# A change to a kernel

A Trainium2 kernel in raw Bass. Each change is traced through the code before it is run; then its result is given, and at the end why.

## The inputs

From the reference program:

~~~python
D_MODEL = 1024
BATCH = 1
SEQ = 256
DEPTH = 1
DEC_BATCH = 1
DEC_SEQ = 1024
PAST_LEN = 128
MIX_WIDTH = D_MODEL
ATTN_WIDTH = MIX_WIDTH // 2
FOURIER_WIDTH = MIX_WIDTH - ATTN_WIDTH
N_ATTN_HEADS = 4
ATTN_HEAD_V = ATTN_WIDTH // N_ATTN_HEADS
ATTN_HEAD_QK = ATTN_HEAD_V // 2
N_FOURIER_GROUPS = 4
FOURIER_GROUP = FOURIER_WIDTH // N_FOURIER_GROUPS
IN_PROJ_WIDTH = 3 * ATTN_WIDTH + FOURIER_WIDTH
Q_BLOCK = 128
PEER_HEADS = 8
PEER_N_KEYS = 128
PEER_N_EXPERTS = PEER_N_KEYS * PEER_N_KEYS
PEER_QUERY_DIM = 128
PEER_HALF = PEER_QUERY_DIM // 2
PEER_TOPK = 16
TOKEN_BLOCK = 128
LN_EPS = 1e-5
RMS_EPS = 1e-5
DEEPNORM_ALPHA = (2 * DEPTH) ** 0.25
DEEPNORM_BETA = (8 * DEPTH) ** -0.25
kernel_name = 'hybrid_diffattn_fnet_peer_encoder'
_drawn_inputs = setup_inputs
def setup_inputs(seed: int = 0) -> dict:
    key = jax.random.key(seed)
    ks = jax.random.split(key, 24)
    f32 = jnp.float32
    def nrm(k, shape, scale):
        return jax.random.normal(k, shape, f32) * scale
    col_scale = jnp.concatenate([jnp.ones((2 * ATTN_WIDTH,), f32),
                                 jnp.full((ATTN_WIDTH + FOURIER_WIDTH,), DEEPNORM_BETA, f32)])
    return {
        'x_prompt': nrm(ks[0], (BATCH, SEQ, D_MODEL), 1.0),
        'x_sample': nrm(ks[1], (DEC_BATCH, DEC_SEQ, D_MODEL), 1.0),
        'ln_in_g': 1.0 + nrm(ks[2], (D_MODEL,), 0.02),
        'ln_in_b': nrm(ks[3], (D_MODEL,), 0.02),
        'w_in': nrm(ks[4], (DEPTH, D_MODEL, IN_PROJ_WIDTH), D_MODEL ** -0.5) * col_scale,
        'lambda_q1': nrm(ks[5], (DEPTH, ATTN_HEAD_QK), 0.1),
        'lambda_k1': nrm(ks[6], (DEPTH, ATTN_HEAD_QK), 0.1),
        'lambda_q2': nrm(ks[7], (DEPTH, ATTN_HEAD_QK), 0.1),
        'lambda_k2': nrm(ks[8], (DEPTH, ATTN_HEAD_QK), 0.1),
        'subln_g': 1.0 + nrm(ks[9], (DEPTH, ATTN_HEAD_V), 0.02),
        'w_fourier': nrm(ks[10], (DEPTH, N_FOURIER_GROUPS, FOURIER_GROUP, FOURIER_GROUP),
                         FOURIER_GROUP ** -0.5 * DEEPNORM_BETA),
        'b_fourier': nrm(ks[11], (DEPTH, N_FOURIER_GROUPS, FOURIER_GROUP), 0.02),
        'w_out': nrm(ks[12], (DEPTH, MIX_WIDTH, D_MODEL), MIX_WIDTH ** -0.5 * DEEPNORM_BETA),
        'ln1_g': 1.0 + nrm(ks[13], (DEPTH, D_MODEL), 0.02),
        'ln1_b': nrm(ks[14], (DEPTH, D_MODEL), 0.02),
        'peer_wq': nrm(ks[15], (DEPTH, D_MODEL, PEER_HEADS * PEER_QUERY_DIM), D_MODEL ** -0.5),
        'peer_subkeys': nrm(ks[16], (DEPTH, PEER_HEADS, 2, PEER_N_KEYS, PEER_HALF), PEER_HALF ** -0.5),
        'peer_u': nrm(ks[17], (DEPTH, PEER_N_EXPERTS, D_MODEL), D_MODEL ** -0.5),
        'peer_v': nrm(ks[18], (DEPTH, PEER_N_EXPERTS, D_MODEL), DEEPNORM_BETA),
        'ln2_g': 1.0 + nrm(ks[19], (DEPTH, D_MODEL), 0.02),
        'ln2_b': nrm(ks[20], (DEPTH, D_MODEL), 0.02),
    }
def setup_inputs(seed=0):
    import zlib
    import numpy as np
    out = dict(_drawn_inputs(seed))
    spreads = {}
    factors = {}
    for name, (base, spread) in spreads.items():
        noise = np.random.default_rng([zlib.crc32(name.encode()), seed]).standard_normal(out[name].shape)
        drawn = base * np.exp(spread * noise) if base else spread * noise
        out[name] = __import__('jax').numpy.asarray(drawn.astype(out[name].dtype))
    for name, factor in factors.items():
        out[name] = (out[name] * factor).astype(out[name].dtype)
    return out
~~~

## The kernel

This version passes the check below. Parts that the changes do not touch are left out, as marked.

~~~python
from collections import namedtuple
from contextlib import ExitStack
import numpy as np
import concourse.bass as bass
from concourse import mybir
F32 = mybir.dt.float32
U32 = mybir.dt.uint32
F32R = mybir.dt.float32r
BF16 = mybir.dt.bfloat16
ALU = mybir.AluOpType
ACT = mybir.ActivationFunctionType
AX = mybir.AxisListType
P = 128
D = 1024
DC = D // P
S_PROMPT, S_SAMPLE = 256, 1024
NT = (S_PROMPT + S_SAMPLE) // P
T = NT * P
H = 4
HF = 4
DQK = 64
PH = 8
NK = 128
TOPK = 16
NSLOT = PH * TOPK
# ... lines 26 to 31 left out
NT_P = S_PROMPT // P
DIST_W = 2 * S_SAMPLE - P
RING = 8
NG_P, NG_S = 2, 3
NG = NG_P + NG_S
# ... lines 37 to 42 left out
assert FILL_BEFORE + ACTS_AT_UNIT * FILL_UNIT == NG_P * 128
ND = NT - NG
TD = ND * P
HN = TD // 2
ROUND = 4
# ... lines 48 to 53 stand in the diff
PIECES, GATES_A, GATES_B = 35, 25, 34
PIECES_AT = [7] * 5 + [0] + [6] * 5 + [5]
HELD_AT = [0, 6]
RING_1 = 5
PHASE_2 = (NH - 1) * 2 * NSLOT
assert NR == HALF_AT[-1] and sum(PIECES_AT) == NH * PIECES and len(PIECES_AT) <= NR
# ... lines 60 to 62 left out
ROWS = [(2, 3)] * (NT - NG)
LOOKED = [*range(NG, NT), NT_P]
SCORED = [*range(NT_P), *HELD, *LOOKED]
assert RING == RING_P and 2 * HN == TD and 2 * NSLOT % RING_P == 0
WIDE_A, NARROW_B = 4, 4
NCAND = WIDE_A * TOPK + (TOPK - WIDE_A) * NARROW_B
assert all(a < WIDE_A or b < NARROW_B for a in range(TOPK) for b in range(TOPK) if (a + 1) * (b + 1) <= TOPK)
NEG = -3.0e38
LAST = [*range(NT_P, NG), *(NG + t for t in (2, 3, 0, 1, 4))]
# ... lines 72 to 74 left out
Scratch = namedtuple("Scratch", "scur cand pick vals idf pabf iab eidf posu pshift pquot iu which")
def token_blocks():
# ... lines 77 to 83 stand in the diff
        def sb(name, at, cols, dt=F32):
            assert origin + 4 * (at + cols) <= nc.sbuf_usable_end
            return nc.alloc_sbuf_tensor_at(name, [P, cols], dt, offset=origin + 4 * at)
        def sem(name):
            return ctx.enter_context(nc.semaphore(name))
        BIG, XLN, QK, WB, GB, SM = 0, 20480, 30720, 40960, 49152, 51200
        big = sb("big", BIG, NT * 2 * D)
        xln = sb("xln", XLN, NT * D)
        qk = sb("qk", QK, DC * T)
        wbuf = sb("wbuf", WB, 8 * D)
        gb = sb("gb", GB, 2 * D)
        ident = sb("ident", SM, P)
        idx_sb = sb("idx_sb", SM + P, NG * P, U32)
        small = sb("small", SM + (NG + 1) * P, 1240)
        ah_sb, al_sb = sb("ah_sb", BIG, 4 * TD, F32R), sb("al_sb", BIG + 4 * TD, 4 * TD, F32R)
        peer_sb = sb("peer_sb", BIG + 8 * TD, 2 * D)
# ... lines 100 to 106 left out
        uh_sb = [sb(f"uh_sb{k}", a, D, F32R) for k, a in enumerate(u_at)]
        ul_sb = [sb(f"ul_sb{k}", a + D, D, F32R) for k, a in enumerate(u_at)]
        u_raw = [sb(f"u_raw{k}", a + D, D) for k, a in enumerate(u_at)]
# ... lines 110 to 116 left out
        xtb = [big[:, 0:2 * D].rearrange("p (c t) -> p c t", c=DC), big[:, 2 * D:10 * D].rearrange("p (c t) -> p c t", c=DC)]
# ... lines 118 to 190 left out
        def lookup_area(take, apart):
            scores = take(2 * PH * NK)
            room = take(PH * NCAND + NSLOT * TOPK // 2) if apart else scores[:, 0:PH * NCAND + NSLOT * TOPK // 2]
            return Scratch(
# ... lines 195 to 199 left out
                pabf=take(NSLOT).bitcast(BF16).rearrange("p (c s) -> p c s", c=2),
                iab=take(2 * NSLOT).rearrange("p (c s) -> p c s", c=2),
                eidf=room[:, 0:NSLOT],
                posu=take(NSLOT).bitcast(U32).rearrange("p (h k) -> p h k", h=PH),
                pshift=take(2 * NSLOT).bitcast(U32).rearrange("p (c s) -> p c s", c=2),
                pquot=take(2 * NSLOT).bitcast(BF16).rearrange("p (c s) -> p c s", c=4),
                iu=take(2 * PH * TOPK).bitcast(U32).rearrange("p (r k) -> p r k", r=2 * PH),
                which=take(TOPK * PH // 2).bitcast(BF16).rearrange("p (a h) -> p a h", a=TOPK))
        pre, look = lookup_area(wk, True), lookup_area(lk, False)
        iab = pre.iab
        hot = big[:, 10 * D:12 * D].rearrange("p (w b n) -> p w b n", w=2, b=8)
        slot_t = wk(3 * P).rearrange("p (w t) -> p w t", w=3)
        xq = wk(3 * NSLOT).bitcast(BF16).rearrange("p (q c s) -> p q c s", q=3, c=2)
# ... lines 213 to 219 stand in the diff
        idx = idx_sb[:, 0:NG * P].rearrange("p (t s) -> p t s", t=NG)
        fixed_p = [big[:, 0:D], big[:, D:2 * D], qk[:, 0:D], qk[:, D:2 * D]]
        ring_trunk = fixed_p + [xn[:, NT - KEPT + k, :] for k in range(KEPT)]
        ring_late = fixed_p + [big[:, (16 + k) * D:(17 + k) * D] for k in range(KEPT)]
        assert len(ring_trunk) == len(ring_late) == RING_P
        def row_p(n):
            return (ring_trunk if n < FILL_TRUNK else ring_late)[n % RING_P]
        act_p, coef_p, gact_p, gates_p = (big[:, 10 * D + 2 * k * NSLOT:10 * D + 2 * (k + 1) * NSLOT]
                                          .rearrange("p (t s) -> p t s", t=NG_P) for k in range(4))
        sum_p = big[:, 11 * D:12 * D]
        spread = [wbuf[:, :].rearrange("p (j t) -> p j t", j=NK), big[:, 0:8 * D].rearrange("p (j t) -> p j t", j=NK)]
        xh = xh_sb[:, :].rearrange("p (c t) -> p c t", c=DC)
        xl = xl_sb[:, :].rearrange("p (c t) -> p c t", c=DC)
        ah = ah_sb[:, :].rearrange("p (e t) -> p e t", e=ROUND)
        al = al_sb[:, :].rearrange("p (e t) -> p e t", e=ROUND)
        uh = [u[:, :].rearrange("p (c i) -> p c i", c=DC) for u in uh_sb]
        ul = [u[:, :].rearrange("p (c i) -> p c i", c=DC) for u in ul_sb]
        vh = vh_sb[:, :].rearrange("p (e d) -> p e d", e=ROUND)
        vl = vl_sb[:, :].rearrange("p (e d) -> p e d", e=ROUND)
        vr = v_raw[:, :].rearrange("p (e d) -> p e d", e=ROUND)
        g_in_two = [gate_sb[:, 0:TD], big[:, 8 * TD + 2 * D:9 * TD + 2 * D]]
        hid = [gate_sb[:, TD:2 * TD], gate_sb[:, 2 * TD:3 * TD]]
        act, coef, gact = (big[:, 9 * TD + 2 * D + k * NSLOT:9 * TD + 2 * D + (k + 1) * NSLOT] for k in range(3))
        assert 9 * TD + 2 * D + 3 * NSLOT <= 8 * D
        ring = [peer_sb[:, 0:D], xn[:, 0, :], xn[:, 1, :]] + [late_sb[:, k * D:(k + 1) * D] for k in range(5)]
# ... lines 245 to 252 stand in the diff
        acc = [twin[2], twin[3], twin[1], twin[0], twin[1]]
        assert len(acc) == ND
        act_psum = [t[:, :].rearrange("p (h n) -> p h n", h=2) for t in twin[:2]]
        def bank(n):
            return twin[n // 2][:, 512 * (n % 2):512 * (n % 2) + 512]
        def score_bank(t, c):
            return bank(4 * t + c if t < NT_P else (6 if t in (*HELD, *LOOKED[:2]) else 2) + c % 2)
        x_in = [sem(f"x_in{t}") for t in range(NT)]
        gain_in = [sem(f"gain_in{k}") for k in range(3)]
# ... lines 262 to 299 left out
        g_mm, g_ev = sem("g_mm"), sem("g_ev")
        g_out = [sem(f"g_out{m}") for m in range(2)]
# ... lines 302 to 307 stand in the diff
        vh_done, vl_done = sem("vh_done"), sem("vl_done")
        h_mm, hid_done = sem("h_mm"), sem("hid_done")
        gated, ah_done, al_done = sem("gated"), sem("ah_done"), sem("al_done")
# ... lines 311 to 317 left out
        merged_p = sem("merged_p")
# ... lines 319 to 322 left out
        y_done, y_out = sem("y_done"), sem("y_out")
        block = ctx.enter_context(nc.Block())
        turns, spent = [], [2 * NG_P * NSLOT // RING_P] * RING
        for n in range(2 * NG_S * NSLOT):
            k = n % (RING_1 if n < PHASE_2 else RING)
# ... lines 328 to 333 stand in the diff
            h = max(k for k in range(2 * NG_S) if HALF_AT[k] <= q)
# ... lines 335 to 341 stand in the diff
            looks = [("look", sum(pieces[:q]) + n) for n in range(pieces[q])]
            if q < HALF_AT[1] and HELD[0] == NT_P:
                return looks + slots
            both = sorted([((k + 0.5) / len(x), x[k]) for x in (slots, looks) for k in range(len(x))])
            return [what for _, what in both]
        def round_of(piece):
            return next(r for r in range(NR) if sum(PIECES_AT[:r + 1]) > piece)
        @block.sync
        def _(sp):
            w_in_v = w_in.rearrange("(c p) n -> p c n", p=P)
            w_out_v = w_out.rearrange("(c p) n -> p c n", p=P)
            wq_v = wq.rearrange("(c p) n -> p c n", p=P)
            def load_consts(b):
                cc, scn, wf, bf = four_c[b]
                sp.dma_start(cc, dft_chan[0]).then_inc(four_in, 16)
                sp.dma_start(scn, dft_chan[1]).then_inc(four_in, 16)
                sp.dma_start(wf, w_f.rearrange("g c e -> c g e")).then_inc(four_in, 16)
                sp.dma_start(bf, b_f.rearrange("g e -> e g"), allow_slow_non_contiguous=True).then_inc(four_in, 16)
            def load_gains(k, g, b):
                sp.dma_start(g_row, g.partition_broadcast(P)).then_inc(gain_in[k], 16)
                sp.dma_start(b_row, b.partition_broadcast(P)).then_inc(gain_in[k], 16)
# ... lines 363 to 372 left out
            for k in range(2):
                sp.dma_start(dft_p[:, k], dft_prompt[k].rearrange("(c p) s -> p c s", p=P)).then_inc(dft_in[k], 16)
            for a, v in enumerate((lq1, lk1, lq2, lk2)):
                sp.dma_start(lam4[:, a, :], v.partition_broadcast(P)).then_inc(lam_in, 16)
            sp.dma_start(sub_g, subln_g.partition_broadcast(P)).then_inc(lam_in, 16)
            sp.dma_start(w_out_p, w_out_v).then_inc(w_out_in, 16)
            sp.dma_start(sk_p, skt.rearrange("c d h n -> (c d) h n")).then_inc(sk_in, 16)
# ... lines 380 to 387 left out
            for k in range(KEPT):
                sp.dma_start(kept[k * P:(k + 1) * P, :], xn[:, NT - KEPT + k, :]).then_inc(kept_out, 16)
# ... lines 390 to 394 left out
            for n in (1, 2):
                for k in range(2):
# ... lines 397 to 400 left out
                    sp.dma_start(w2[:, k], dft_sample[k].rearrange("(c p) s -> p c s", p=P)[
# ... lines 402 to 411 left out
            for k in range(KEPT):
                sp.dma_start(xn[:, NT - KEPT + k, :], kept[k * P:(k + 1) * P, :]).then_inc(x_in[NT - KEPT + k], 16)
            sp.wait_ge(wo_mm, 2 * NT)
            for m in range(8):
                sp.dma_start(w8[:, m], wq_v[:, :, m * P:(m + 1) * P]).then_inc(block_in[m], 16)
# ... lines 417 to 427 stand in the diff
            g_by_i = gates.rearrange("j i t -> i j t")
            for m in range(2):
# ... lines 430 to 433 left out
            with sp.Fori(0, ND - 1) as i:
                for m in range(2):
# ... lines 436 to 445 stand in the diff
                sp.dma_start(g_in_two[c % 2], gates[c]).then_inc(g_in[c % 2], 16)
            def load_v(q, e):
                if q:
                    sp.wait_ge(y_mm, q * NA)
                sp.dma_start(vr[:, e, :], v_by_j[q * ROUND + e]).then_inc(v_in[e], 16)
            def load_held(k):
                if k:
# ... lines 453 to 458 stand in the diff
            store_gates(ND - 1, 1)
            sp.wait_ge(held_out, 16 * NH)
            load_held(0)
            for e in range(ROUND):
                load_v(0, e)
            sp.wait_ge(started, 1)
            load_u(2)
            sp.wait_ge(g_out[1], 16 * (ND + 1))
            for c in range(2):
                load_gates(c)
            for q in range(NR):
                for e in range(ROUND):
# ... lines 471 to 484 stand in the diff
                sp.wait_ge(y_done, NT_P + n + 1)
                sp.dma_start(out[t * P:(t + 1) * P, :], xn[:, t, :]).then_inc(y_out, 16)
            sp.wait_ge(y_out, 16 * NT)
        @block.gpsimd
        def _(pool):
# ... lines 490 to 504 left out
            for n in range(2 * NG_P * NSLOT):
# ... lines 506 to 524 left out
                pool.indirect_dma_start(row_p(n), None, (pu, pv)[v],
                                        bass.IndirectOffsetOnAxis(ap=idx[:, t, c:c + 1], axis=0))\
                    .then_inc(row_in_p[n % RING_P], 16)
            pool.wait_ge(o_norm, NT)
            pool.wait_ge(ot_ev, NT)
# ... lines 530 to 536 stand in the diff
                made[0] += 1
                ins.then_inc(tab_step, 1)
                pool.wait_ge(tab_step, made[0])
# ... lines 540 to 581 left out
            for n in range(2 * NG_S * NSLOT):
                g, v, c = n // (2 * NSLOT), n // NSLOT % 2, n % NSLOT
                k, before = turns[n]
                if v == 0 and c == 0:
                    pool.wait_ge(retrieved, NT - NG_S + g + 1)
# ... lines 587 to 599 left out
        def _(act_e):
            def evac(dst, src, func=ACT.Copy, **kw):
                return nc.scalar.activation(dst, src, func, **kw)
# ... lines 603 to 616 left out
            def take_vf(b):
                t0, nt = BATCHES[b]
                n = 2 * t0
                for m in range(2):
                    for t in range(t0, t0 + nt):
                        act_e.wait_ge(vf_mm, n + 1)
                        evac(vf[:, t, 512 * m:512 * m + 512], bank(n % 8)).then_inc(vf_ev, 1)
                        n += 1
            def take_fourier(b, blocks):
                bf, trig, zt = four_c[b][3], trigb[b], ztb[b]
                act_e.wait_ge(four_in, 64 * (b + 1))
                for n in blocks:
                    w, tok = (S_PROMPT, 0) if b == 0 else (512, 512 * (n - 1))
                    for j in range(2 * HF):
# ... lines 631 to 633 left out
                        evac(trig[:, j // HF, j % HF, 0:w], bank(j % 4)[:, 0:w]).then_inc(dft_ev, 1)
                    for g in range(HF):
# ... lines 636 to 639 left out
                        evac(zt[:, m % 2, 0:w], bank(4 + m % 2)[:, 0:w]).then_inc(z_ev, 1)
# ... lines 641 to 643 left out
            def take_output(v):
# ... lines 645 to 650 left out
                evac(vf[:, tq, 512 + h * P:512 + (h + 1) * P], o, scale=rinv[:, v % 2, 0:1]).then_inc(o_ev, 1)
            def attend(of):
                mine = [u for u, (_, b, _) in enumerate(units) if b == of]
                for u in mine:
# ... lines 655 to 669 left out
                    if u == mine[0] + ACTS_AT_UNIT:
                        act_e.wait_ge(acts_p, 1)
                        evac(gact_p, act_p, ACT.Gelu_apprx_tanh).then_inc(gacts_p, 1)
# ... lines 673 to 696 left out
            def load_scores(t, turn):
                if t:
                    act_e.wait_ge(sc_used, turn)
                for c in range(4):
                    act_e.wait_ge(sc_mm, 4 * place_of(t) + c + 1)
                    last = evac(pre.scur.rearrange("p r n -> p (r n)")[:, 512 * c:512 * c + 512], score_bank(t, c))
                    last.then_inc(sc_ev, 1)
                act_e.wait_ge(sc_ev, 4 * place_of(t) + 4)
                act_e.sem_inc(sc_cur, 1)
            def hold_scores(t):
                for c in range(4):
                    act_e.wait_ge(sc_mm, 4 * place_of(t) + c + 1)
                    evac(staged[t - HELD[0]][:, 512 * c:512 * c + 512], score_bank(t, c)).then_inc(sc_ev, 1)
            def gate_exps(turn):
                act_e.wait_ge(best_sub, turn + 1)
                flat = best.rearrange("p h k -> p (h k)")
                nc.scalar.activation(flat, flat, ACT.Exp).then_inc(gate_exp, 1)
# ... lines 714 to 729 left out
            for n in range(8, 24):
                m, a = divmod(n - 8, 2)
                take_qk(1, m, 512 * a, 512, n)
                if n == 8 + 3:
                    load_scores(1, 1)
                if n == 8 + 5:
                    gate_exps(0)
            gate_exps(1)
# ... lines 738 to 743 left out
            act_e.wait_ge(wo_mm, 2 * NT)
            for k in range(1, len(QUERY_BLOCKS)):
# ... lines 746 to 755 stand in the diff
                act_e.wait_ge(dist_mm, i * NB + b + 1)
                act_e.wait_ge(g_mm, i * NB + b + 1)
                nc.scalar.activation(hot[:, 1, 4 * (b % 2):4 * (b % 2) + GB_T, :].rearrange("p k n -> p (k n)"),
                                     bank(4 + b % 2), ACT.Relu, bias=iota_row[:, 1:2], scale=-1.0).then_inc(hot_j, 1)
            def hot_i_rows(i, b):
# ... lines 761 to 763 left out
                for k in range(at, GB_T):
                    t = GB_T * b + k
                    c = (k - at) * NK
                    last = nc.scalar.activation(hot[:, 0, 4 * (b % 2) + k, :], bank(b % 2)[:, c:c + NK], ACT.Relu,
# ... lines 768 to 776 left out
            def spread_tile(i, left):
# ... lines 778 to 782 left out
                evac(slot_t[:, 2, :], bank(0)[:, P:2 * P]).then_inc(turn_ev, 1)
                act_e.wait_ge(turn_ev, i + 1)
                for b in range(NB + 2):
                    if left > 1 and b == LOAD_AT:
                        load_scores(LOOKED[i + 2], NT_P + i + 2)
                    if left > 0 and b == EXP_AT:
                        gate_exps(NT_P + i + 1)
# ... lines 790 to 796 left out
            act_e.sem_inc(hid_done, 2)
# ... lines 798 to 800 left out
            for n in range(2 * ND):
                t, half = divmod(n, 2)
# ... lines 803 to 811 stand in the diff
            def load_x(g):
                evac(xcur, xn[:, NG_P + g, :]).then_inc(x_cur, 1)
# ... lines 814 to 820 stand in the diff
                         act_psum[c % 2][:, :, 0:HN], ACT.Gelu_apprx_tanh).then_inc(hid_done, 1)
                def gated_hi(e):
                    c = q * ROUND + e
                    act_e.wait_ge(gated, c + 1)
                    if q and e == 0:
# ... lines 826 to 833 stand in the diff
                    load_x(0)
                gated_hi(0)
                next_u(3)
                v_hi(q, 0)
                gelu(1)
                v_hi(q, 1)
                gated_hi(1)
                v_hi(q, 2)
                gelu(2)
                v_hi(q, 3)
                gated_hi(2)
                next_u(4)
                gelu(3)
                gated_hi(3)
                next_u(5)
                next_u(6)
                for k in range(NH):
                    if q == round_of(k * PIECES + GATES_A):
                        gate_exps(NT - NH + k)
                for g in range(NG_S):
                    if q == HALF_AT[2 * g + 1] - 1:
                        act_e.wait_ge(acts, g + 1)
                        evac(gact, act, ACT.Gelu_apprx_tanh).then_inc(gacts, 1)
                    if g and q == HALF_AT[2 * g] - 1:
                        act_e.wait_ge(merged, g)
                        load_x(g)
# ... lines 860 to 868 left out
        def _(pe):
# ... lines 870 to 936 left out
            def att_scores(u, first):
                h, b, qt = units[u]
                w_all = BATCHES[b][1] * P
                for c in range(2):
                    if not first:
                        pe.wait_ge(biased, 2 * (u - 1) + c + 1)
                    rows = slice(c * DQK, (c + 1) * DQK)
# ... lines 944 to 967 left out
            def attend(of):
                mine = [u for u, (_, b, _) in enumerate(units) if b == of]
# ... lines 970 to 996 left out
            def scores_of(t):
                b = int(t >= NT_P)
                a = t - BATCHES[b][0]
                for n in range(4):
                    c, h4 = divmod(n, 2)
                    if b:
                        pe.wait_ge(sc_ev, 4 * place_of(t) + n - 1)
                    rows = slice(c * DQK, (c + 1) * DQK)
                    for j in range(4):
                        h = 4 * h4 + j
                        last = nc.tensor.matmul(score_bank(t, n)[:, j * NK:(j + 1) * NK],
                                                qkb[b][rows, h, a * P:(a + 1) * P], skb[b][rows, h, :],
                                                start=True, stop=True)
                    last.then_inc(sc_mm, 1)
# ... lines 1011 to 1049 left out
            for t in range(NT_P):
                scores_of(t)
# ... lines 1052 to 1059 left out
            attend(1)
            project_out(1, wfull)
# ... lines 1062 to 1070 stand in the diff
                r, g = divmod(b, 8)
                at = ROWS[i][1]
                last = nc.tensor.matmul(bank(4 + b % 2), stack[:, r, 1, :], tab[:, g, :, :].rearrange("p k n -> p (k n)"),
                                        start=True, stop=True)
                if at < GB_T:
                    last = nc.tensor.matmul(bank(b % 2)[:, 0:(GB_T - at) * NK], stack[:, r, 0, :],
                                            tab[:, g, at:GB_T, :].rearrange("p k n -> p (k n)"), start=True, stop=True)
                last.then_inc(dist_mm, 1)
            for i in range(ND):
                pe.wait_ge(retrieved, NT_P + i + 1)
                if i:
                    pe.wait_ge(sc_ev, 4 * place_of(LOOKED[i + 1]) + 4)
# ... lines 1083 to 1094 left out
                for b in range(NB):
# ... lines 1096 to 1108 left out
                    if b == SCORES_AT and i + 2 < len(LOOKED):
                        scores_of(LOOKED[i + 2])
            for n in range(2 * ND):
# ... lines 1112 to 1116 left out
                for c in range(4):
                    j = 4 * half + c
                    last = nc.tensor.transpose(bank(n % 8)[:, c * P:(c + 1) * P], xn[:, NG + t, j * P:(j + 1) * P],
# ... lines 1120 to 1130 stand in the diff
                    for lhs, rhs in ((uh, xh), (uh, xl), (ul, xh)):
                        for h in range(2):
                            last = nc.tensor.matmul(
                                act_psum[e % 2][:, h, 0:HN], lhs[k_u][:, k, :], rhs[:, k, h * HN:(h + 1) * HN],
                                start=(k == 0 and rhs is xh and lhs is uh), stop=(k == DC - 1 and lhs is ul))
                last.then_inc(h_mm, 1)
            def sums(q, first, final):
                def part(t, e):
                    toks = slice(t * P, (t + 1) * P)
                    begins = e == 0 and (t >= WHOLE or first)
                    ends = e == ROUND - 1 and (t >= WHOLE or final)
# ... lines 1142 to 1147 left out
                def ready(e):
                    pe.wait_ge(ah_done, q * ROUND + (e + 1))
                    pe.wait_ge(al_done, q * ROUND + (e + 1))
                    pe.wait_ge(vh_done, q * ROUND + (e + 1))
                    pe.wait_ge(vl_done, q * ROUND + (e + 1))
                for t in range(WHOLE):
                    for e in range(ROUND - 1):
# ... lines 1155 to 1161 stand in the diff
                            ready(e)
                        last = part(t, e)
                    last.then_inc(y_mm, 1)
                for t in range(WHOLE):
                    last = part(t, ROUND - 1)
                    if final:
                        last.then_inc(y_mm, 1)
                pe.wait_ge(y_add, q * NA + (ND + 1))
# ... lines 1170 to 1183 stand in the diff
            def link(ins):
                done[0] += 1
# ... lines 1186 to 1191 left out
            def ln_apply(which, t0, t1, ready, k, gains, rows=(g_row, b_row)):
# ... lines 1193 to 1195 left out
                dve.wait_ge(gain_in[k], gains)
                for t in range(t0, t1):
                    r = xn[:, t, :]
                    link(nc.vector.scalar_tensor_tensor(out=r, in0=r, scalar=mv[:, t, 0:1], in1=rows[0],
# ... lines 1200 to 1207 left out
            def attend(of, between):
# ... lines 1209 to 1214 left out
                mine = [u for u, (_, b, _) in enumerate(units) if b == of]
                for u in mine:
# ... lines 1217 to 1219 left out
                    first = w - P - qt * P
# ... lines 1221 to 1237 left out
                dve.wait_ge(o_ev, 2 * (mine[-1] + 1))
# ... lines 1239 to 1265 left out
            def fill(count):
                for n in range(filled[0], min(filled[0] + count, 2 * NG_P * NSLOT)):
# ... lines 1268 to 1273 left out
                    else:
# ... lines 1275 to 1284 left out
                        if c == NSLOT - 1:
                            for m in (n - 1, n):
                                dve.wait_ge(row_used_p[m % RING_P], m // RING_P + 1)
                            nc.vector.tensor_tensor(y, y, sum_p, ALU.add).then_inc(merged_p, 1)
                            dve.wait_ge(merged_p, t + 1)
# ... lines 1290 to 1294 left out
            def prompt_coefs():
# ... lines 1296 to 1299 left out
                dve.wait_ge(coefs_p, 1 + NG_P)
# ... lines 1301 to 1329 left out
            def restart():
                dve.wait_ge(chain, steps[0])
                dve.sem_clear(chain)
                steps[0] = 0
            def u_lo(c):
                k = c % U_SLOTS
                dve.wait_ge(uh_done, c + 1)
                nc.vector.tensor_tensor(ul_sb[k][:, :], u_raw[k][:, :], uh_sb[k][:, :].bitcast(F32), ALU.subtract)\
                    .then_inc(ul_done, 1)
            def v_lo(q, e):
                dve.wait_ge(vh_done, q * ROUND + e + 1)
                nc.vector.tensor_tensor(vl[:, e, :], vr[:, e, :], vh[:, e, :].bitcast(F32), ALU.subtract)\
                    .then_inc(vl_done, 1)
            def retrieval(turn, w, tile, options):
# ... lines 1344 to 1359 left out
                def rows(r, k):
# ... lines 1361 to 1397 left out
                def lookup(c, part):
# ... lines 1399 to 1406 left out
                    elif part == 1:
                        rows = w.idf.rearrange("p (c a h) -> p c a h", c=2, a=TOPK)[:, c, :, :]
# ... lines 1409 to 1437 left out
                def gates_b():
# ... lines 1439 to 1443 left out
                    else:
                        dst = gates_p[:, tile, :] if tile < NG_P else gates_g[:, tile - NG_P, :]
# ... lines 1446 to 1448 left out
                out_p = [lambda r=r, k=k: rows(r, k) for r in range(0, 2 * PH, 2) for k in range(2)] + [sums]
# ... lines 1450 to 1452 left out
            for t in range(NT_P):
                for n, piece in enumerate(retrieval(t, pre, t, 3)):
                    piece()
                    if t and n < FILL_BESIDE:
                        fill(1)
                restart()
            fill(FILL_BEFORE - filled[0])
            attend(1, fill_unit)
# ... lines 1461 to 1472 stand in the diff
                    t = GB_T * b + k
                    last = nc.vector.tensor_scalar(hot[:, 0, 4 * (b % 2) + k, :], iota_row, slot_t[:, 0, t:t + 1],
                                                   slot_t[:, 2, t:t + 1], ALU.is_equal, ALU.mult)
                last.then_inc(hot_v, 1)
            def spread_unit(i, pieces):
                dve.wait_ge(turn_ev, i + 1)
                for b in range(NB):
                    hot_rows(i, b, ROWS[0])
                    for piece in pieces[(b * len(pieces) + NB - 1) // NB:((b + 1) * len(pieces) + NB - 1) // NB]:
                        piece()
                restart()
            with dve.Fori(0, ND - 1) as i:
                spread_unit(i, retrieval(i + (NT_P + 1), pre, None, 5))
            spread_unit(ND - 1, retrieval(NT_P + ND, pre, NT_P, 5))
            for n in range(2 * ND):
                t, half = divmod(n, 2)
                cols = slice(t * P, (t + 1) * P)
                rows = slice(4 * half, 4 * half + 4)
                dve.wait_ge(xh_ev, n + 1)
                nc.vector.tensor_tensor(xl[:, rows, cols], bank(n % 8).rearrange("p (c t) -> p c t", c=4),
                                        xh[:, rows, cols].bitcast(F32), ALU.subtract).then_inc(xl_ev, 1)
# ... lines 1494 to 1503 left out
            def slot(n):
# ... lines 1505 to 1520 left out
            def merge(g):
                for n in (2 * NSLOT * (g + 1) - 2, 2 * NSLOT * (g + 1) - 1):
                    slot_done(n)
                y = xn[:, NG_P + g, :]
                nc.vector.tensor_tensor(y, y, xcur, ALU.add).then_inc(merged, 1)
            def coefficients(g):
                for n in range(2 * NSLOT * g + NSLOT - RING, 2 * NSLOT * g + NSLOT):
                    slot_done(n)
                dve.sem_inc(acts, 1)
                dve.wait_ge(gacts, g + 1)
                nc.vector.tensor_tensor(coef, gact, gates_g[:, g, :], ALU.mult).then_inc(coefs, 1)
# ... lines 1532 to 1538 stand in the diff
                dve.wait_ge(ah_done, c + 1)
                e = c % ROUND
                nc.vector.tensor_tensor(al[:, e, :], hid[c % 2], ah[:, e, :].bitcast(F32), ALU.subtract)\
                    .then_inc(al_done, 1)
            def add(q, k):
                t = WHOLE + k
                dve.wait_ge(y_mm, q * NA + k + 1 + (WHOLE if q == NR - 1 and t == ND - 1 else 0))
                dve.wait_ge(y_add, q * NA + ND + k)
                nc.vector.tensor_tensor(xn[:, NG + t, :], xn[:, NG + t, :], acc[t][:, :], ALU.add).then_inc(y_add, 1)
            def add_whole(t):
                dve.wait_ge(y_mm, (NR - 1) * NA + NA - 1 + t + 1)
                nc.vector.tensor_tensor(xn[:, NG + t, :], xn[:, NG + t, :], acc[t][:, :], ALU.add)\
# ... lines 1551 to 1556 left out
            def item(what, n):
                if what == "slot":
                    slot(n)
                else:
                    looks[n]()
                    if n % PIECES == PIECES - 1:
                        restart()
            def peer_round(q):
                for g in range(NG_S):
                    if q == HALF_AT[2 * g]:
                        dve.wait_ge(x_cur, g + 1)
                    if q == HALF_AT[2 * g + 1]:
                        coefficients(g)
                todo = items_of(q)
                for what in DVE_ORDER.split():
                    if what == "p":
                        if q:
                            add(q - 1, NA - 1)
                    elif what[0] == "g":
                        gated_part(q * ROUND + int(what[1]))
# ... lines 1577 to 1584 stand in the diff
                        add(q, int(what[1]))
                    elif what == "n":
                        if q == NR - 1:
                            last_part(0)
                    elif what == "m":
                        if q == NR - 1:
                            last_rows(0)
                    else:
                        for _ in range(len(todo) if what == "*" else min(1, len(todo))):
                            item(*todo.pop(0))
                assert not todo
                for g in range(NG_S):
                    if q == HALF_AT[2 * g + 2] - 1:
                        merge(g)
            def last_part(n):
                a, b = LAST_PARTS[n]
                own = slice(NT_P + a, NT_P + b)
                for p in range(a, b):
# ... lines 1603 to 1607 left out
                    else:
# ... lines 1609 to 1611 left out
                        dve.wait_ge(y_add, (NR - 1) * NA + ND + k + 1)
# ... lines 1613 to 1616 left out
            def last_rows(n):
# ... lines 1618 to 1621 left out
                dve.wait_ge(gain_in[2], 64)
                for p in range(a, b):
# ... lines 1624 to 1626 left out
                    nc.vector.scalar_tensor_tensor(out=r, in0=r, scalar=rstd[:, NT_P + p:NT_P + p + 1], in1=gains_s[1],
                                                   op0=ALU.mult, op1=ALU.add).then_inc(y_done, 1)
# ... lines 1629 to 1636 left out
def kernel(**inputs):
# ... lines 1638 to 1642 left out
    arrays = {
# ... lines 1644 to 1647 left out
        "ln1_g": f["ln1_g"][0], "ln1_b": f["ln1_b"][0], "wq": f["peer_wq"][0],
        "skt": _np.ascontiguousarray(f["peer_subkeys"][0].transpose(1, 3, 0, 2)).reshape(2, DQK, PH, NK),
        "pu": f["peer_u"][0],
        "ut": f["peer_u"][0].reshape(P, NK, DC, P).transpose(1, 3, 2, 0).reshape(NK, P, D),
        "pv": f["peer_v"][0], "ln2_g": f["ln2_g"][0], "ln2_b": f["ln2_b"][0],
        "dft_sample": _np.stack(dft_tables(S_SAMPLE, (S_SAMPLE * P) ** -0.5)).astype(_np.float32),
        "dft_prompt": _np.stack(dft_tables(S_PROMPT, (S_PROMPT * P) ** -0.5)).astype(_np.float32),
        "dft_chan": _np.stack([c, -s]).astype(_np.float32),
    }
    nc = _bacc.Bacc("TRN2", target_bir_lowering=False, num_devices=1)
    args, feed = [], {}
    for name, a in arrays.items():
        feed[f"in_{name}"] = _np.ascontiguousarray(a)
        args.append(nc.dram_tensor(f"in_{name}", a.shape, F32, kind="ExternalInput").ap())
# ... lines 1662 to 1667 stand in the diff
    y = r.results[0]["out_y"]
    return y[None, :S_PROMPT], y[None, S_PROMPT:]
~~~

## The check

Each version is built for the chip and then run in the instruction-level simulator with its race detector on. The run must end, and the outputs must be finite and agree with the reference within bounds. A version can fail by a data race, a semaphore race, a deadlock, NaN or inf, wrong values, a read of memory that it has not written, or a refusal by the build. The simulator fills memory that was never written with NaN and refuses most reads of bytes that still belong to an earlier tile.

## Change 1, to the kernel above

~~~diff
--- before.py
+++ after.py
@@ -48,6 +48,9 @@
 NR = NK // ROUND
 WHOLE = 2
 U_SLOTS = 3
+AHEAD = [ROUND * q + ROUND - 1 for q in range(1, NR, 2)][-16:]
+COMPUTED = [c for c in range(NK) if c not in AHEAD]
+AHEAD_SLOTS, EXP_AHEAD, GAINS_AHEAD = 3, len(AHEAD) - 3, len(AHEAD) - 6
 NH = 2
 HELD = range(NG - NH, NG)
 HALF_AT = [0, 6, 12, 17, 22, 27, 32]
@@ -77,7 +80,7 @@
     return [(a, min(a + 512, T)) for a in range(0, T, 512)]
 QUERY_BLOCKS = [(a, a + 2) for a in range(0, NT, 2)]
 def build(nc, x, ln_g, ln_b, w_in, lq1, lk1, lq2, lk2, subln_g, w_f, b_f, w_out, ln1_g, ln1_b,
-          wq, skt, pu, ut, pv, ln2_g, ln2_b, dft_sample, dft_prompt, dft_chan, gates, kept, held, out):
+          wq, skt, pu, ut, pv, ln2_g, ln2_b, dft_sample, dft_prompt, dft_chan, gates, kept, held, hidden, out):
     ctx = ExitStack()
     with ctx:
         origin = (nc.sbuf_base + 31) // 32 * 32
@@ -213,7 +216,7 @@
         sq = pre.pquot[:, 0:2, :]
         stack = wk(4 * NSLOT).bitcast(BF16).rearrange("p (r c s) -> p r c s", r=4, c=2)
         ident_h = wk(P // 2).bitcast(BF16)
-        tab = big[:, 8 * D:10 * D].bitcast(BF16).rearrange("p (g k n) -> p g k n", g=8, k=4)
+        tab = qk[:, 0:2 * D].bitcast(BF16).rearrange("p (g k n) -> p g k n", g=8, k=4)
         hot_flat = hot.rearrange("p w b n -> p (w b n)")
         val, digit1, digit0 = (hot_flat[:, k * NK:(k + 1) * NK] for k in range(3))
         pick32 = hot_flat[:, 3 * NK:3 * NK + 32]
@@ -245,8 +248,12 @@
         assert len(ring) == RING
         xcur = peer_sb[:, D:2 * D]
         gates_g = gb[:, 2 * D - NG_S * NSLOT:2 * D].rearrange("p (t s) -> p t s", t=NG_S)
-        staged = [big[:, a * D:(a + 2) * D] for a in (2, 4)]
-        gains_p = (big[:, 8 * D:9 * D], big[:, 9 * D:10 * D])
+        staged = [wbuf[:, a * D:(a + 2) * D] for a in (0, 2)]
+        u_ahead = [wbuf[:, (4 + k) * D:(5 + k) * D].rearrange("p (c i) -> p c i", c=DC) for k in range(AHEAD_SLOTS)]
+        x_ahead = xtb[1][:, :, (NG - NT_P) * P:]
+        hid_ahead = [gb[:, D:D + TD], wbuf[:, 7 * D:7 * D + TD]]
+        assert D + TD <= 2 * D - NG_S * NSLOT
+        gains_p = (big[:, 0:D], big[:, D:2 * D])
         gains_s = (big[:, 18 * D:19 * D], big[:, 19 * D:20 * D])
         twin = [ctx.enter_context(nc.psum_tensor(f"twin{b}", [P, 1024], F32)) for b in range(4)]
         wide = twin[2:]
@@ -302,6 +309,8 @@
         xh_mm, xh_ev, xl_ev = sem("xh_mm"), sem("xh_ev"), sem("xl_ev")
         u_in = [sem(f"u_in{k}") for k in range(U_SLOTS)]
         v_in = [sem(f"v_in{e}") for e in range(ROUND)]
+        ua_in = [sem(f"ua_in{k}") for k in range(AHEAD_SLOTS)]
+        ahead_mm, ahead_ev, ahead_out, ahead_in = sem("ahead_mm"), sem("ahead_ev"), sem("ahead_out"), sem("ahead_in")
         held_out, held_in = sem("held_out"), sem("held_in")
         g_in = [sem(f"g_in{e}") for e in range(2)]
         uh_done, ul_done = sem("uh_done"), sem("ul_done")
@@ -328,6 +337,8 @@
             turns.append((k, spent[k]))
             spent[k] += 1
         NA = ND - WHOLE
+        def nth(c):
+            return sum(1 for k in COMPUTED if k < c)
         def place_of(t):
             return SCORED.index(t)
         def items_of(q):
@@ -335,7 +346,7 @@
             mine = range(HALF_AT[h], HALF_AT[h + 1])
             pieces = [PIECES_AT[r] if r < len(PIECES_AT) else 0 for r in range(NR)]
             total = NSLOT + sum(pieces[r] for r in mine)
-            share = [2 if r < NR - 1 else 1 for r in mine]
+            share = [(7, 6)[r % 2] if r < NR - 1 else 3 for r in mine]
             ends = [total * sum(share[:r + 1 - mine[0]]) // sum(share) - sum(pieces[mine[0]:r + 1]) for r in mine]
             first = ends[q - mine[0] - 1] if q > mine[0] else 0
             slots = [("slot", h * NSLOT + n) for n in range(first, ends[q - mine[0]])]
@@ -417,11 +428,25 @@
             sp.wait_ge(x1_done, NT)
             sp.dma_start(skb[1], skt.rearrange("c d h n -> (c d) h n")).then_inc(sk_in, 16)
             sp.wait_ge(wq_mm, 8 * len(QUERY_BLOCKS))
-            for rows, v in zip(gains_p, (ln2_g, ln2_b)):
-                sp.dma_start(rows, v.partition_broadcast(P)).then_inc(gain_in[2], 16)
+            def load_ahead(k):
+                if k >= AHEAD_SLOTS:
+                    sp.wait_ge(ahead_mm, k - AHEAD_SLOTS + 1)
+                sp.dma_start(u_ahead[k % AHEAD_SLOTS].rearrange("p c i -> p (c i)"), ut[AHEAD[k]])\
+                    .then_inc(ua_in[k % AHEAD_SLOTS], 16)
+            for k in range(AHEAD_SLOTS):
+                load_ahead(k)
             for k, t in enumerate(HELD):
                 sp.wait_ge(sc_ev, 4 * place_of(t) + 4)
                 sp.dma_start(held[k], staged[k]).then_inc(held_out, 16)
+            for k in range(len(AHEAD)):
+                if k == GAINS_AHEAD:
+                    sp.wait_ge(merged_p, NG_P)
+                    for rows, v in zip(gains_p, (ln2_g, ln2_b)):
+                        sp.dma_start(rows, v.partition_broadcast(P)).then_inc(gain_in[2], 16)
+                if k + AHEAD_SLOTS < len(AHEAD):
+                    load_ahead(k + AHEAD_SLOTS)
+                sp.wait_ge(ahead_ev, k + 1)
+                sp.dma_start(hidden[k], hid_ahead[k % 2]).then_inc(ahead_out, 16)
             for t in range(NT_P):
                 sp.wait_ge(y_done, t + 1)
                 sp.dma_start(out[t * P:(t + 1) * P, :], xn[:, t, :]).then_inc(y_out, 16)
@@ -436,10 +461,13 @@
                     store_gates(i, m)
             store_gates(ND - 1, 0)
             v_by_j = pv.rearrange("(i j) d -> j i d", j=NK)
-            def load_u(c):
-                if c >= U_SLOTS:
-                    sp.wait_ge(h_mm, c - U_SLOTS + 1)
-                sp.dma_start(u_raw[c % U_SLOTS][:, :], ut[c]).then_inc(u_in[c % U_SLOTS], 16)
+            def load_u(n):
+                if n >= U_SLOTS:
+                    sp.wait_ge(h_mm, n - U_SLOTS + 1)
+                sp.dma_start(u_raw[n % U_SLOTS][:, :], ut[COMPUTED[n]]).then_inc(u_in[n % U_SLOTS], 16)
+            def load_hidden(c):
+                sp.wait_ge(al_done, c - 1)
+                sp.dma_start(hid[c % 2], hidden[AHEAD.index(c)]).then_inc(ahead_in, 16)
             def load_gates(c):
                 if c >= 2:
                     sp.wait_ge(gated, c - 1)
@@ -453,6 +481,7 @@
                     sp.wait_ge(retrieved, NT - NH + k)
                 sp.dma_start(look.scur.rearrange("p r n -> p (r n)"), held[k]).then_inc(held_in, 16)
             sp.wait_ge(g_out[0], 16 * (ND + 1))
+            sp.wait_ge(ahead_out, 16 * len(AHEAD))
             load_u(0)
             sp.wait_ge(sc_ev, 4 * NT)
             load_u(1)
@@ -471,14 +500,17 @@
                     if q:
                         load_v(q, e)
                 for k in range(ROUND):
-                    if q * ROUND + k + 3 < NK:
-                        load_u(q * ROUND + k + 3)
-                    if q * ROUND + k + 2 < NK:
-                        load_gates(q * ROUND + k + 2)
+                    c = q * ROUND + k
+                    if c in COMPUTED and nth(c) + U_SLOTS < len(COMPUTED):
+                        load_u(nth(c) + U_SLOTS)
+                    if c + 2 < NK:
+                        load_gates(c + 2)
+                    if c + 2 in AHEAD:
+                        load_hidden(c + 2)
                 for n in range(1, NH):
                     if q == HELD_AT[n] - 1:
                         load_held(n)
-            sp.wait_ge(h_mm, NK - 2)
+            sp.wait_ge(h_mm, len(COMPUTED) - 1)
             for rows, v in zip(gains_s, (ln2_g, ln2_b)):
                 sp.dma_start(rows, v.partition_broadcast(P)).then_inc(gain_in[2], 16)
             for n, t in enumerate(LAST):
@@ -530,7 +562,6 @@
             pool.wait_ge(merged_p, NG_P)
             options(pre.which)
             pool.wait_ge(iota_done, 5)
-            pool.wait_ge(y_done, NT_P)
             pool.wait_ge(wq_mm, 8 * len(QUERY_BLOCKS))
             made = [0]
             def then(ins):
@@ -746,10 +777,18 @@
                 take_queries(k)
             for t in HELD:
                 hold_scores(t)
+            load_scores(LOOKED[0], NT_P)
+            for k in range(len(AHEAD)):
+                if k == EXP_AHEAD:
+                    gate_exps(NT_P)
+                act_e.wait_ge(ahead_mm, k + 1)
+                if k >= 2:
+                    act_e.wait_ge(ahead_out, 16 * (k - 1))
+                evac(hid_ahead[k % 2].rearrange("p (h t) -> p h t", h=2), act_psum[k % 2][:, :, 0:HN],
+                     ACT.Gelu_apprx_tanh).then_inc(ahead_ev, 1)
+            load_scores(LOOKED[1], NT_P + 1)
             take_std(4, 0, NT_P)
-            load_scores(LOOKED[0], NT_P)
-            load_scores(LOOKED[1], NT_P + 1)
-            gate_exps(NT_P)
+            act_e.wait_ge(ahead_out, 16 * len(AHEAD))
             act_e.wait_ge(held_out, 16 * NH)
             act_e.wait_ge(y_done, NT_P)
             def hot_j_rows(i, b):
@@ -803,9 +842,9 @@
                 act_e.wait_ge(xh_mm, n + 1)
                 evac(xh[:, 4 * half:4 * half + 4, t * P:(t + 1) * P],
                      bank(n % 8).rearrange("p (c t) -> p c t", c=4)).then_inc(xh_ev, 1)
-            def u_hi(c):
-                act_e.wait_ge(u_in[c % U_SLOTS], 16 * (c // U_SLOTS + 1))
-                evac(uh_sb[c % U_SLOTS][:, :], u_raw[c % U_SLOTS][:, :]).then_inc(uh_done, 1)
+            def u_hi(n):
+                act_e.wait_ge(u_in[n % U_SLOTS], 16 * (n // U_SLOTS + 1))
+                evac(uh_sb[n % U_SLOTS][:, :], u_raw[n % U_SLOTS][:, :]).then_inc(uh_done, 1)
             def v_hi(q, e):
                 act_e.wait_ge(v_in[e], 16 * (q + 1))
                 evac(vh[:, e, :], vr[:, e, :]).then_inc(vh_done, 1)
@@ -814,7 +853,9 @@
             def peer_round(q):
                 def gelu(e):
                     c = q * ROUND + e
-                    act_e.wait_ge(h_mm, c + 1)
+                    if c in AHEAD:
+                        return
+                    act_e.wait_ge(h_mm, nth(c) + 1)
                     if c >= 2:
                         act_e.wait_ge(al_done, c - 1)
                     evac(hid[c % 2].rearrange("p (h t) -> p h t", h=2),
@@ -826,8 +867,9 @@
                         act_e.wait_ge(y_mm, q * NA)
                     evac(ah[:, e, :], hid[c % 2]).then_inc(ah_done, 1)
                 def next_u(k):
-                    if q * ROUND + k < NK:
-                        u_hi(q * ROUND + k)
+                    c = q * ROUND + k - U_SLOTS
+                    if c in COMPUTED and nth(c) + U_SLOTS < len(COMPUTED):
+                        u_hi(nth(c) + U_SLOTS)
                 gelu(0)
                 if q == 0:
                     act_e.wait_ge(g_out[1], 16 * (ND + 1))
@@ -1062,9 +1104,20 @@
             for k in range(1, len(QUERY_BLOCKS)):
                 project_queries(k, w8)
             pe.wait_ge(sk_in, 32)
-            for t in (*HELD, *LOOKED[:2]):
+            for t in (*HELD, LOOKED[0]):
                 scores_of(t)
+            for k in range(len(AHEAD)):
+                pe.wait_ge(ua_in[k % AHEAD_SLOTS], 16 * (k // AHEAD_SLOTS + 1))
+                if k >= 2:
+                    pe.wait_ge(ahead_ev, k - 1)
+                for c in range(DC):
+                    for h in range(2):
+                        last = nc.tensor.matmul(act_psum[k % 2][:, h, 0:HN], u_ahead[k % AHEAD_SLOTS][:, c, :],
+                                                x_ahead[:, c, h * HN:(h + 1) * HN], start=(c == 0), stop=(c == DC - 1))
+                last.then_inc(ahead_mm, 1)
+            scores_of(LOOKED[1])
             pe.wait_ge(sc_ev, 4 * place_of(LOOKED[1]) + 4)
+            pe.wait_ge(ahead_ev, len(AHEAD))
             pe.sem_inc(g_mm, 2)
             pe.wait_ge(tab_done, 32)
             def distances(i, b):
@@ -1120,11 +1173,13 @@
                                                ident[:, :])
                 last.then_inc(xh_mm, 1)
             pe.wait_ge(xl_ev, 2 * ND)
-            def activations(q, slot, e):
-                c, k_u = q * ROUND + e, (slot * ROUND + e) % U_SLOTS
-                pe.wait_ge(uh_done, c + 1)
-                pe.wait_ge(ul_done, c + 1)
-                pe.wait_ge(hid_done, c + 1)
+            def activations(q, e):
+                c, n = q * ROUND + e, nth(q * ROUND + e)
+                k_u = n % U_SLOTS
+                pe.wait_ge(uh_done, n + 1)
+                pe.wait_ge(ul_done, n + 1)
+                if c >= 2:
+                    pe.wait_ge(hid_done, nth(c - 1) + 2)
                 if e < 2:
                     pe.wait_ge(y_add, q * NA + (ND - 1 + e))
                 for k in range(DC):
@@ -1155,7 +1210,7 @@
                         if t == 0:
                             ready(e)
                         part(t, e)
-                pe.wait_ge(hid_done, q * ROUND + (ROUND + 2))
+                pe.wait_ge(hid_done, nth(q * ROUND + ROUND) + 2)
                 for t in range(WHOLE, ND - 1):
                     for e in range(ROUND):
                         if t == WHOLE and e == ROUND - 1:
@@ -1170,14 +1225,15 @@
                 for e in range(ROUND):
                     last = part(ND - 1, e)
                 last.then_inc(y_mm, 1)
-            def peer_round(q, slot, first=False, final=False):
+            def peer_round(q, first=False, final=False):
                 for e in range(ROUND):
-                    activations(q, slot, e)
+                    if q * ROUND + e in COMPUTED:
+                        activations(q, e)
                 sums(q, first, final)
-            peer_round(0, 0, first=True)
+            peer_round(0, first=True)
             for q in range(1, NR - 1):
-                peer_round(q, q)
-            peer_round(NR - 1, NR - 1, final=True)
+                peer_round(q)
+            peer_round(NR - 1, final=True)
         @block.vector
         def _(dve):
             done = [0]
@@ -1461,12 +1517,12 @@
             assert filled[0] == FILL_TRUNK
             add_mix(1, lambda n: fill(FILL_HALF))
             fill(2 * NG_P * NSLOT)
+            for piece in retrieval(NT_P, pre, None, 5):
+                piece()
+            restart()
             for t in range(NT_P):
                 ln_stats(t)
             ln_apply(4, 0, NT_P, y_done, 2, 32, gains_p)
-            for piece in retrieval(NT_P, pre, None, 5):
-                piece()
-            restart()
             def hot_rows(i, b, rows):
                 dve.wait_ge(g_mm, i * NB + b + 1)
                 for k in range(*rows):
@@ -1532,7 +1588,10 @@
                 nc.vector.tensor_scalar(xn[:, NG_P + g, :], xcur, ALPHA, None, ALU.mult).then_inc(coefs, 1)
                 dve.wait_ge(coefs, g * 2 + 2)
             def gated_part(c):
-                dve.wait_ge(hid_done, c + 3)
+                if c in AHEAD:
+                    dve.wait_ge(ahead_in, 16 * (AHEAD.index(c) + 1))
+                else:
+                    dve.wait_ge(hid_done, nth(c) + 3)
                 dve.wait_ge(g_in[c % 2], 16 * (c // 2 + 1))
                 nc.vector.tensor_tensor(hid[c % 2], hid[c % 2], g_in_two[c % 2], ALU.mult).then_inc(gated, 1)
             def lo_part(c):
@@ -1577,8 +1636,9 @@
                     elif what[0] == "l":
                         lo_part(q * ROUND + int(what[1]))
                     elif what[0] == "u":
-                        if q * ROUND + int(what[1]) < NK:
-                            u_lo(q * ROUND + int(what[1]))
+                        c = q * ROUND + int(what[1]) - U_SLOTS
+                        if c in COMPUTED and nth(c) + U_SLOTS < len(COMPUTED):
+                            u_lo(nth(c) + U_SLOTS)
                     elif what[0] == "v":
                         v_lo(q, int(what[1]))
                     elif what[0] == "a":
@@ -1662,6 +1722,7 @@
     args.append(nc.dram_tensor("spread_gates", (NK, P, TD), F32, kind="Internal").ap())
     args.append(nc.dram_tensor("kept_rows", (KEPT * P, D), F32, kind="Internal").ap())
     args.append(nc.dram_tensor("held_scores", (NH, P, 2 * PH * NK), F32, kind="Internal").ap())
+    args.append(nc.dram_tensor("hidden_ahead", (len(AHEAD), P, TD), F32, kind="Internal").ap())
     args.append(nc.dram_tensor("out_y", (T, D), F32, kind="ExternalOutput").ap())
     build(nc, *args)
     r = _run(nc, [feed], core_ids=[0])
~~~

### Trace

1. Diff inventory, in order.
 - AHEAD, COMPUTED and the lengths AHEAD_SLOTS, EXP_AHEAD, GAINS_AHEAD are added.
 - `hidden` is a new DRAM argument.
 - `tab` moves from big[8D:10D] to qk[0:2D].
 - `staged` moves to wbuf[0:4D] and `gains_p` to big[0:2D].
 - New views: `u_ahead` wbuf[4D:7D], `x_ahead` in xtb[1], `hid_ahead` in gb and wbuf[7D:].
 - New semaphores: ua_in[3], ahead_mm, ahead_ev, ahead_out, ahead_in.
 - `nth` and new slot shares.
 - SP: ahead loads, gains moved, hidden stores, and loads by computed index.
 - Pool: the y_done wait goes.
 - ACT: a 16-trip ahead loop; gelu and next_u are renumbered.
 - PE: ahead matmuls on twin[0] and twin[1]; hid_done waits are renumbered.
 - DVE: retrieval before the prompt LN; gated_part and u_lo are renumbered.
 - DRAM `hidden_ahead` is allocated.

2. Numbers. ND=5, TD=640, HN=320, NR=32. AHEAD is 4q+3 for odd q: 7, 15, ..., 127, so 16 entries, and COMPUTED has 112. EXP_AHEAD=13, GAINS_AHEAD=10. The `hidden` shape is (16, 128, 640), and `hid_ahead` is 640 wide. `D + TD` = 1664 and 2048-384 = 1664, so the assert holds and gates_g is only adjacent. x_ahead starts at column 384 of 1024 and is 640 wide.

3. Is the u ring consistent? SP `load_u(n)` waits `h_mm >= n-2`. ACT calls u_hi(nth(c)+3) for each computed c, and DVE calls the same index. For q=1, c=4,5,6 give n=7,8,9 and c=7 is skipped. Round 2 starts at c=8 with nth(8)=7, loaded at c=4. At the end, c=124..126 give nth=109..111 and no load beyond 111. The old wait NK-2=126 freed slot 125%3=2. The new wait 111 frees n=110, and 110%3=2, the same slot. This is consistent.

4. Are the hid_done counts right? ACT adds 2 first. At c=8 PE waits nth(7)+2=9, which covers gelu(6), the last gelu on twin[0]. At c=9 it waits nth(8)+2=9; c=7 made no use of twin[1]. sums(31) waits nth(128)+2=114, the total. For c=0 and 1 the wait is gone. Those banks' earlier transposes are covered by `pe.wait_ge(xl_ev, 2 * ND)`, since DVE waits xh_ev for each. Closed.

5. Can `load_hidden(c)` overwrite a live hid? It waits `al_done >= c-1`, the al of c-2, the last reader, and al itself waits ah_done. The load of 7 needs al_done 6. gelu(9) waits al_done 8. The load of 15 waits al_done 14, which lies after gated_part(7) took ahead_in 16, so only one ahead_in DMA is ever in flight. The old gelu(c) had the same al_done condition, so the placement on DVE adds no cycle.

6. Who uses the moved regions? The old wbuf contents are w8, and SP waits wq_mm in full before load_ahead. The staged writes follow sc_mm, which follows the query matmuls. fixed_p shares big[0:2D] with gains_p, and SP waits merged_p 2 before the gains. It also shares qk[0:2D] with tab, and Pool waits merged_p 2. spread[0] and spread[1] are written only after ACT has passed ahead_out 256, held_out and y_done. Whether a late load lands on qk[0:2D] while the last tile reads tab depends on left-out addresses.

7. Are PSUM banks free at ahead k=0? HELD and LOOKED[:2] scores use banks 6 and 7, and ahead uses 0 to 3. PE's scores for LOOKED[0], place 4, wait sc_ev 15 to 18. ACT evacuates those held scores after take_queries, so banks 0 to 3 have been evacuated as far as the printed calls show. At k=2 PE waits ahead_ev 1, so twin[0] has been read.

8. Does the startup hang? ACT loads LOOKED[0] before the loop. At k=13 it waits best_sub, which DVE reaches after fill. SP at k=10 waits merged_p, also after fill, which Pool's gathers feed. LOOKED[1] is scored after PE's loop and taken after ACT's loop. DVE finishes retrieval and then LN, and take_std now comes later on ACT to match. No cycle is seen.

9. Is each hid_ahead store finished before its buffer is rewritten? ACT: `if k >= 2: act_e.wait_ge(ahead_out, 16 * (k - 1))`. SP: `sp.wait_ge(ahead_ev, k + 1)` then `sp.dma_start(hidden[k], hid_ahead[k % 2]).then_inc(ahead_out, 16)`. At k=2 ACT wants 16, meaning store 0 is done, before writing gb[D:D+640].

10. Can store 1 be in flight by then? SP issues store 0 after ahead_ev 1. For its trip 1 it passes load_ahead(4) on ahead_mm 2, waits ahead_ev 2 and issues store 1. No SP wait names ahead_out, and ahead_mm and ahead_ev say nothing about store 0's completion. ACT's evacuations 0 and 1 need no ahead_out. So stores 0 and 1 can both be outstanding when ACT waits for 16.

11. What does 16 then mean? The Trainium skill's "DMA: Bandwidth & Descriptors" says each participating engine adds its own part, DMAs do not finish in FIFO order, and two in flight on one semaphore can fill the count before the earlier one has landed. Thus 15 increments of store 0 and one of store 1 meet the wait, and ACT rewrites a buffer still being read. A middle trip repeats it: at k=8 the wait is 112 with stores 6 and 7 outstanding; at k=15 it is 224 with 13 and 14.

12. Does another line separate them? The two hid_ahead buffers share one semaphore, while ua_in, u_in, v_in, g_in and g_out have one per slot. held_out is awaited only at its full total, and the gain_in[2] groups are separated by later waits. The final ahead_out 256 wait is sound, but it does not mend the intermediate ones.

13. Weighing. The u ring, hid_done counts, PSUM banks and startup order close; the tab address question stays unseen. The intermediate ahead_out waits can be met by increments of two unordered stores from k=2 on. The forecast is that the detector reports this semaphore race, with the buffer overwrite as its consequence.

Verdict before the run: it fails with a semaphore race (chance of passing: 9 in 100).

### Result

The version failed with a semaphore race.

~~~text
SemaphoreRace: Activation (I-8869) waits for semaphore $207 ahead_out >= 16, which can be met by SP (I-189) (incremented it to 16) and also by SP (I-193) (incremented it to 32): on hardware the wait may pass after either.
~~~

## Trying a fix

Steps 9 to 11 found this. The Activation wait for `ahead_out >= 16` is the one at k=2; I-189 is the store at k=0, I-193 the store at k=1. One wait on SP before each store orders every later increment after the counted ones.

~~~diff
--- before.py
+++ after.py
@@ -447,4 +447,6 @@
                     load_ahead(k + AHEAD_SLOTS)
                 sp.wait_ge(ahead_ev, k + 1)
+                if k:
+                    sp.wait_ge(ahead_out, 16 * k)
                 sp.dma_start(hidden[k], hid_ahead[k % 2]).then_inc(ahead_out, 16)
             for t in range(NT_P):
~~~

Store k now starts only after the k earlier stores have landed, so an intermediate ACT wait for `16 * (k - 1)` has one possible set of increments. The new SP wait depends only on stores already issued, so it closes no cycle, and both final totals stay 256. The remaining risk is a second fault hidden so far, likeliest the left-out addresses around `tab` in `qk`. Chance of passing: 77 in 100.

The patched version passed the check.

The run confirms that ordering the stores removes the race; the patched version was not run on a chip. The cause's "before each store" is inexact: `if k:` skips store 0, which needs no wait. The patch cures the fault but adds more order than buffer reuse needs: adjacent stores no longer overlap, and the next trip's `load_ahead` queues behind that wait. One semaphore per buffer, as with `g_in`, would make reuse safe without either.

## Why change 1 failed

A wait for at least a count of DMA increments is safe only against an uncounted increment that is ordered after the wait or after the increments counted. The rule is the race detector's, and the Trainium skill's "DMA: Bandwidth & Descriptors" gives the reason: engines finish independently. Before the change there were no `hidden` stores and no `ahead_out`, so no earlier order was lost; the new lines lacked one. On a chip ACT could overwrite `hid_ahead[0]` while store 0 still reads it, so harm is possible; not run.

The trace in hindsight. The forecast of the trace was right. Steps 9 to 12 decided it, and the later instances also recount: at k=8 the wait is 112 (stores 6 and 7), at k=15 it is 224 (13 and 14). One clause of step 10 is false as written: "No SP wait names ahead_out". SP does wait `sp.wait_ge(ahead_out, 16 * len(AHEAD))`, but only after all the stores, so in the failing version none of its waits inside the store loop names it and the step's conclusion stands. Step 6 left the address of `tab` beside late loads open, and steps 7 and 8 leaned on left-out lines of `take_queries`, `fill` and Pool; the pass of the patched version, which keeps those placements, settles them for the simulator, not for the chip.

To carry over. For each wait for at least a count, list the increments of that semaphore that the wait does not count, such as those of another buffer's DMA, and check that each is ordered after the wait or after the increments that the wait counts.
